# A change to a kernel

A Trainium2 kernel in Tile. Each change is traced through the code before it is run; then its result is given, and at the end why.

## The inputs

From the reference program:

~~~python
D_MODEL = 1024
BATCH = 1
SEQ = 256
DEPTH = 2
N_MEM = 256
EPS = 1e-6
ROPE_THETA = 10000.0
Q_BLOCK = 128
HY_CH = D_MODEL // 2
HY_ORDER = 2
HY_EMB = 33
HY_BANDS = (HY_EMB - 1) // 2
HY_FFN = 64
HY_FAST_PCT = 0.3
HY_SLOW_PCT = 1.5
HY_TARGET = 1e-2
MLA_HEADS = 8
MLA_NOPE = 64
MLA_ROPE = 32
MLA_V = 64
MLA_QK = MLA_NOPE + MLA_ROPE
MLA_Q_RANK = D_MODEL // 4
MLA_KV_RANK = D_MODEL // 8
IN_EVEN = (HY_ORDER + 1) * HY_CH + MLA_Q_RANK + MLA_KV_RANK + MLA_ROPE
MIX_EVEN = HY_CH + MLA_HEADS * MLA_V
DIFF_HEADS = 8
DIFF_HD = D_MODEL // DIFF_HEADS // 2
SUBLN_EPS = 1e-5
X_HEADS = 4
X_HD = D_MODEL // X_HEADS
D_FF = 4 * D_MODEL
N_EVEN = (DEPTH + 1) // 2
N_ODD = DEPTH // 2
kernel_name = "hybrid_hyena_mla_diffattn_encoder"
~~~

The reference program's inputs, by name, type and shape:

~~~text
x: float32 [1, 256, 1024]
mem: float32 [1, 256, 1024]
ev_w_in: float32 [1, 1024, 1952]
ev_conv_w: float32 [1, 3, 1536]
ev_conv_b: float32 [1, 1536]
hy_w1: float32 [1, 33, 64]
hy_b1: float32 [1, 64]
hy_w2: float32 [1, 64, 64]
hy_b2: float32 [1, 64]
hy_w3: float32 [1, 64, 2048]
hy_freq: float32 [1, 64]
hy_skip: float32 [1, 2, 512]
mla_q_norm: float32 [1, 256]
mla_w_uq: float32 [1, 256, 768]
mla_kv_norm: float32 [1, 128]
mla_w_ukv: float32 [1, 128, 1024]
ev_w_out: float32 [1, 1024, 1024]
od_w_qkv: float32 [1, 1024, 3072]
dif_lq1: float32 [1, 64]
dif_lk1: float32 [1, 64]
dif_lq2: float32 [1, 64]
dif_lk2: float32 [1, 64]
dif_subln: float32 [1, 128]
od_w_out: float32 [1, 1024, 1024]
norm_mix: float32 [2, 1024]
norm_cross: float32 [2, 1024]
norm_mlp: float32 [2, 1024]
xa_wq: float32 [2, 1024, 1024]
xa_wkv: float32 [2, 1024, 2048]
xa_wo: float32 [2, 1024, 1024]
mlp_up: float32 [2, 1024, 4096]
mlp_down: float32 [2, 4096, 1024]
mem_norm: float32 [1024]
final_norm: float32 [1024]
~~~

## The kernel

This version passes the check below. Parts that the changes do not touch are left out, as marked.

~~~python
import math
from contextlib import ExitStack
import numpy as np
import concourse.bass as bass
import concourse.tile as tile
from concourse import mybir
from concourse._compat import with_exitstack
F32 = mybir.dt.float32
BF16 = mybir.dt.bfloat16
F32R = mybir.dt.float32r
AF = mybir.ActivationFunctionType
ALU = mybir.AluOpType
AX = mybir.AxisListType
P = 128
D = 1024
EPS = 1e-6
# ... lines 17 to 21 left out
C2 = float(np.float32(TWO_PI - C1))
C3 = float(np.float32(TWO_PI - C1 - C2))
PI_LO = 3.1415925
@with_exitstack
def tile_encoder(ctx: ExitStack, tc: tile.TileContext, a: dict, out: bass.AP):
    nc = tc.nc
    PSUM = bass.MemoryType.PSUM
    count = [0]
    def T(pool, shape, dt, tag, **kw):
        count[0] += 1
        return pool.tile(shape, dt, tag=tag, name=f"{tag}_{count[0]}", **kw)
    def pool(name, stack=ctx, **kw):
        return stack.enter_context(tc.tile_pool(name=name, bufs=1, **kw))
    cst = pool("cst")
    ps = pool("ps", space=PSUM)
    cur = {}
# ... lines 38 to 63 stand in the diff
    def split(hi, lo, src):
        nc.scalar.copy(hi, src)
        nc.vector.tensor_tensor(lo, src, hi.bitcast(F32), op=ALU.subtract)
    def mm3(o, l, r, first, last):
        (lh, ll), (rh, rl) = l, r
        nc.tensor.matmul(o, lh, rh, start=first, stop=False)
# ... lines 70 to 76 stand in the diff
        for t in range(2):
            nc.sync.dma_start(dst[t], xv[t])
    def const(p_, name, shape, src=None):
# ... lines 80 to 145 stand in the diff
        for k in range(nk):
            for t in range(2):
                sl = (slice(None), k0 + k, slice(t * P, (t + 1) * P))
                mm3(banks[t][:, :n], (hh[sl], hl[sl]), (wh[:, k, :], wl[:, k, :]),
                    first and k == 0, last and k == nk - 1)
# ... lines 151 to 160 stand in the diff
                    kk = 4 * i + k
                    mm3(bank[:, c * 256:(c + 1) * 256], (wh[sl], wl[sl]), (hh[:, kk, :], hl[:, kk, :]),
                        kk == 0 and c == 0, kk == 7 and c == 1)
# ... lines 164 to 203 stand in the diff
            nc.vector.scalar_tensor_tensor(y, k, -c, y, op0=ALU.mult, op1=ALU.add)
# ... lines 205 to 301 stand in the diff
    CM, SM = rope[:, :, 0:32], rope[:, :, 32:64]
    for t in range(2):
        ln = t2()
        ssq = col(2)
        nc.scalar.activation(ln[:, :256], lat[t][:, :256], AF.Square, accum_out=ssq[:, 0:1])
        nc.scalar.activation(ln[:, 256:384], lat[t][:, 256:384], AF.Square, accum_out=ssq[:, 1:2])
        rq = rstd_of(ssq[:, 0:1], 1, 256, EPS)
        rk = rstd_of(ssq[:, 1:2], 1, 128, EPS)
        nc.vector.scalar_tensor_tensor(ln[:, :256], lat[t][:, :256], rq, gq[:, :256], op0=ALU.mult, op1=ALU.mult)
        nc.vector.scalar_tensor_tensor(ln[:, 256:384], lat[t][:, 256:384], rk, gq[:, 256:], op0=ALU.mult, op1=ALU.mult)
        kp = T(ep, [P, 96], F32, "kp", bufs=2)
        nc.gpsimd.memset(kp[:, :64], 0.0)
        kr = lat[t][:, 384:416]
        tmp = T(ep, [P, 32], F32, "kptmp", bufs=2)
        nc.vector.tensor_tensor(tmp[:, :16], kr[:, 16:], SM[:, t, :16], op=ALU.mult)
# ... lines 317 to 323 stand in the diff
        sl = (slice(None), slice(0, 3), slice(t * P, (t + 1) * P))
# ... lines 325 to 367 stand in the diff
        cb = CM[:, t, :].unsqueeze(1).to_broadcast([P, 8, 32])
        nc.vector.tensor_tensor(tmp[:, :, :16], qp[:, :, 16:], SM[:, t, :16].unsqueeze(1).to_broadcast([P, 8, 16]), op=ALU.mult)
        nc.vector.tensor_tensor(tmp[:, :, 16:], qp[:, :, :16], SM[:, t, 16:].unsqueeze(1).to_broadcast([P, 8, 16]), op=ALU.mult)
# ... lines 371 to 394 stand in the diff
                nc.tensor.transpose(b[:96, c * 256 + t * P:c * 256 + (t + 1) * P], qsb[t][:, hd * 96:(hd + 1) * 96], ident)
# ... lines 396 to 408 stand in the diff
        r0 = 64 * (hd % 2)
        for m in range(2):
# ... lines 411 to 509 stand in the diff
            ul = T(mp, [P, 4, 256], F32R, "ul", bufs=2)
            for j in range(2):
                b = wk()
                proj_w(h, a["mlp_up"][l, 2 * f + j], b)
                r, sq = t2(), t2()
                nc.scalar.activation(r, b, AF.Relu)
                nc.vector.tensor_tensor(sq, r, r, op=ALU.mult)
# ... lines 517 to 541 stand in the diff
    ls = T(op, [P, 2], F32, "ls")
    nc.vector.reduce_sum(ls, lp, axis=AX.X)
    le = T(op, [P, 2], F32, "le")
    nc.scalar.activation(le, ls, AF.Exp)
    nlam = T(op, [P, 1], F32, "nlam")
# ... lines 547 to 565 stand in the diff
        for t in range(2):
# ... lines 567 to 577 stand in the diff
    def od_head(j, c):
        q, k = qkT[0, j], qkT[1, j]
        av = t2()
        a3 = v3(av, 2)
        es_, rs = [], []
        for m in range(2):
            b = wk()
            r0 = 64 * m
# ... lines 586 to 592 stand in the diff
        nc.vector.tensor_scalar(nr, rs[1], nlam, None, op0=ALU.mult)
        for t in range(2):
            nc.vector.tensor_scalar(es_[0][:, t, :], es_[0][:, t, :], rs[0][:, t:t + 1], None, op0=ALU.mult)
            nc.vector.scalar_tensor_tensor(a3[:, t, :], es_[1][:, t, :], nr[:, t:t + 1], es_[0][:, t, :],
# ... lines 597 to 603 stand in the diff
            for m in range(2):
                nc.tensor.matmul(ob[:, t * P:(t + 1) * P], aT[:, m, t * P:(t + 1) * P], vo[j][:, m, c * P:(c + 1) * P],
                                 start=m == 0, stop=m == 1)
            nc.scalar.activation(on[:, t, :], ob[:, t * P:(t + 1) * P], AF.Square, accum_out=ssq[:, t:t + 1])
        r = rstd_of(ssq, 2, P, SUBLN_EPS)
        for t in range(2):
            nc.vector.tensor_scalar(on[:, t, :], ob[:, t * P:(t + 1) * P], r[:, t:t + 1], None, op0=ALU.mult)
            nc.tensor.transpose(ob[:, 256 + t * P:256 + (t + 1) * P], on[:, t, :], ident)
        hd = 4 * j + c
        nc.scalar.activation(cat[0][:, hd, :], ob[:, 256:], AF.Identity, bias=zero, scale=gsub)
        nc.vector.scalar_tensor_tensor(cat[1][:, hd, :], ob[:, 256:], gsub, cat[0][:, hd, :].bitcast(F32),
# ... lines 615 to 645 stand in the diff
    t = np.linspace(0.0, 1.0, 256, dtype=f)[:, None]
    w = f(2.0 * math.pi / 256) * np.arange(256, dtype=f)[:, None]
    bands = np.linspace(1e-4, 15, 16, dtype=f)[None, :]
    feats = np.concatenate([t, np.cos(bands * w), -np.sin(bands * w)], axis=-1).astype(f)
    deltas = np.linspace(math.log(1e-2) / 1.5, math.log(1e-2) / 0.3, 512, dtype=f)
    win = np.exp(-t * np.abs(deltas)[None, :]).astype(f)
    ropes = []
    for dim in (32, 64):
        inv = f(10000.0) ** (-np.arange(0, dim, 2, dtype=f) / f(dim))
        ang = np.arange(256, dtype=f)[:, None] * inv[None, :].astype(f)
        c, s = np.cos(ang), np.sin(ang)
        ropes += [np.concatenate([c, c], 1), np.concatenate([-s, s], 1)]
    rope = np.concatenate(ropes, 1)[tok].reshape(2, P, 192).transpose(1, 0, 2)
    th = np.pi * (np.arange(128, dtype=np.float64) + 0.5) / 256.0
    e, o = tok[:128].astype(np.float64), tok[128:].astype(np.float64)
# ... lines 661 to 663 left out
    dft = np.stack(mats, axis=1)
    c = {
        "c_ident": np.eye(P),
        "c_feats": feats[tok].T,
        "c_win": win[tok].reshape(2, P, 512).transpose(1, 0, 2),
        "c_rope": rope,
        "c_dft": dft,
    }
    return {k: np.ascontiguousarray(v, dtype=f) for k, v in c.items()}
def _layout(i):
    def cols256(w):
        n = w.shape[-1] // 256
        return w.reshape(2, 4, P, n, 256).transpose(3, 0, 2, 1, 4).reshape(n, 2, P, 1024)
    def cols512(w):
        n = w.shape[-1] // 512
        return w.reshape(4, 2, P, n, 512).transpose(3, 0, 2, 1, 4).reshape(n, 4, P, 1024)
    def rows(w):
        return w.reshape(-1, P, 1024)
# ... lines 682 to 687 stand in the diff
        "mem": i["mem"][0],
        "w_hy": cols256(w_in[:, :1536]),
        "w_lat": w_in[:, 1536:].reshape(4, 2, P, 416).transpose(0, 2, 1, 3).reshape(4, P, 832),
        "conv": conv.reshape(4, 12, P).transpose(2, 0, 1),
        "hy_w1": i["hy_w1"][0],
        "hy_w2": i["hy_w2"][0],
        "hy_w3": i["hy_w3"][0],
        "hy_fb": np.stack([i["hy_b1"][0], i["hy_b2"][0], i["hy_freq"][0]], axis=1),
        "hy_skip": i["hy_skip"],
        "mla_q_norm": i["mla_q_norm"][0],
        "mla_kv_norm": i["mla_kv_norm"][0],
        "w_uq": i["mla_w_uq"][0].reshape(2, P, 768),
        "w_ukv": i["mla_w_ukv"][0],
        "w_out_ev": rows(i["ev_w_out"][0]),
        "od_w_qkv": cols512(i["od_w_qkv"][0]),
# ... lines 703 to 718 stand in the diff
    return {k: np.ascontiguousarray(v) for k, v in d.items()}
def kernel(**inputs):
    import concourse.bacc as _bacc
    from concourse.bass_utils import run_bass_kernel_spmd as _run
    data = _layout({k: np.asarray(v) for k, v in inputs.items()})
    data.update(_constants())
    nc = _bacc.Bacc("TRN2", target_bir_lowering=False, num_devices=1)
    arrays, aps = {}, {}
    for name, arr in data.items():
        arrays[f"in_{name}_dram"] = arr
        aps[name] = nc.dram_tensor(f"in_{name}_dram", arr.shape, mybir.dt.from_np(arr.dtype), kind="ExternalInput").ap()
    o = nc.dram_tensor("out_0_dram", (256, D), F32, kind="ExternalOutput").ap()
    with tile.TileContext(nc) as tc:
# ... lines 732 to 734 left out
~~~

## The check

Each version is built for the chip and then run in the instruction-level simulator with its race detector on. The run must end, and the outputs must be finite and agree with the reference within bounds. A version can fail by a data race, a semaphore race, a deadlock, NaN or inf, wrong values, a read of memory that it has not written, or a refusal by the build. The simulator fills memory that was never written with NaN and refuses most reads of bytes that still belong to an earlier tile. Tile gives a tile its slot at its first write; tiles of one tag take their slots in the order in which the code first writes them, while other ready work may be reordered; a deadlock over slots is found when the kernel is built.

## Change 1, to the kernel above

~~~diff
--- before.py
+++ after.py
@@ -38,26 +38,29 @@
     def phase(stack, raw, w, n8, n4, n2):
         cur.update(wp=pool("wp", stack, reuse_waits="tile"), ring=pool("ring", stack, reuse_waits="tile"),
                    raw=raw, w=w, n8=n8, n4=n4, n2=n2)
-    def acc():
-        return T(ps, [P, 512], F32, "acc", bufs=4)
+    def hb():
+        return T(ps, [P, 512], F32, "h", bufs=4)
     def wk():
-        return T(ps, [P, 512], F32, "wk", bufs=2)
+        return T(ps, [P, 512], F32, "b", bufs=3)
     def fl():
-        return T(ps, [P, 512], F32, "fl", bufs=2)
+        return T(ps, [P, 512], F32, "f", bufs=1)
     def t8(dt=F32):
         return T(cur["ring"], [P, 2048], dt, "t8", bufs=cur["n8"])
     def t4(dt=F32):
         return T(cur["ring"], [P, 1024], dt, "t4", bufs=cur["n4"])
     def t2(n=512):
         return T(cur["ring"], [P, 512], F32, "t2", bufs=cur["n2"])[:, :n]
+    def h2(n=512):
+        return T(ep, [P, 512], F32, "h2", bufs=8)[:, :n]
     def col(n=1):
         return T(cst, [P, n], F32, f"col{n}", bufs=16)
     def v3(t, k):
         return t.rearrange("p (k n) -> p k n", k=k)
-    def weight(src, cols=1024):
-        raw = T(cur["wp"], [P, 1024], F32, "raw", bufs=cur["raw"])[:, :cols]
-        hi = T(cur["wp"], [P, 1024], F32R, "whi", bufs=cur["w"])[:, :cols]
-        lo = T(cur["wp"], [P, 1024], F32R, "wlo", bufs=cur["w"])[:, :cols]
+    def weight(src, cols=1024, side=False):
+        wp_, x, nr, nw = (rp, "f", 1, 2) if side else (cur["wp"], "w", cur["raw"], cur["w"])
+        raw = T(wp_, [P, 1024], F32, x + "raw", bufs=nr)[:, :cols]
+        hi = T(wp_, [P, 1024], F32R, x + "hi", bufs=nw)[:, :cols]
+        lo = T(wp_, [P, 1024], F32R, x + "lo", bufs=nw)[:, :cols]
         nc.sync.dma_start(raw, src)
         split(hi, lo, raw)
         return hi, lo
@@ -70,7 +73,7 @@
         nc.tensor.matmul(o, lh, rl, start=False, stop=False)
         nc.tensor.matmul(o, ll, rh, start=False, stop=last)
     es = ExitStack()
-    phase(es, 4, 4, 2, 4, 10)
+    phase(es, 3, 4, 2, 3, 5)
     ep = pool("ep", es)
     xv = a["x"].rearrange("(m two) d -> two m d", two=2)
     def load_x(dst):
@@ -80,66 +83,56 @@
         t = T(p_, shape, F32, name)
         nc.sync.dma_start(t, a[name] if src is None else src)
         return t
-    def gain(src):
-        g = t4()
-        nc.sync.dma_start(g, src.partition_broadcast(P))
-        return g
+    warm = T(cst, [P, P], F32, "warm")
+    nc.gpsimd.memset(warm, 0.0)
+    wb = wk()
+    for i in range(24):
+        nc.tensor.matmul(wb[:, :P], warm, warm, start=True, stop=True)
     xt = [t4(), t4()]
     load_x(xt)
-    g_mix0 = gain(a["norm_mix"][0])
     ident = const(cst, "c_ident", [P, P])
+    gcol = const(cst, "gcol", [P, 7, 8])
     featsT = const(ep, "c_feats", [33, 256])
     w1 = const(ep, "hy_w1", [33, 64])
     w2 = const(ep, "hy_w2", [64, 64])
     fb = const(ep, "hy_fb", [64, 3])
-    win = v3(t4(), 2)
-    nc.sync.dma_start(win, a["c_win"])
-    w3 = [T(cur["wp"], [P, 1024], F32, "raw", bufs=cur["raw"]) for _ in range(2)]
-    for o in range(2):
-        nc.sync.dma_start(w3[o][:64, :], a["hy_w3"][:, o * 1024:(o + 1) * 1024])
-    dft = const(ep, "c_dft", [P, 10, P])
-    skip = v3(t4(), 2)[0:1]
-    nc.sync.dma_start(skip, a["hy_skip"])
     conv = const(ep, "conv", [P, 4, 12])
-    rope = const(cst, "c_rope", [P, 2, 192])
-    gq = T(ep, [P, 384], F32, "gq")
-    nc.sync.dma_start(gq[:, :256], a["mla_q_norm"].partition_broadcast(P))
-    nc.sync.dma_start(gq[:, 256:], a["mla_kv_norm"].partition_broadcast(P))
-    lamv = const(cst, "dif_l", [P, 4, 64], a["dif_l"].partition_broadcast(P))
-    subln = const(cst, "dif_subln", [P, 1])
-    mhalf = T(cst, [P, 16], F32, "mhalf")
+    mhalf = T(cst, [P, 2], F32, "mhalf")
     nc.gpsimd.memset(mhalf, -0.5)
     zero = T(cst, [P, 1], F32, "zero")
     nc.gpsimd.memset(zero, 0.0)
     junk = T(cst, [P, D], BF16, "junk")
-    CE, SE, CO, SO, NCO, NSO = (dft[:, i, :] for i in range(6))
-    GC = [dft[:, 6, :], dft[:, 8, :]]
-    GS = [dft[:, 7, :], dft[:, 9, :]]
     def rstd_of(ssq, n, dim, eps):
         r = col(n)
         nc.gpsimd.tensor_scalar(r, ssq, 1.0 / dim, eps, op0=ALU.mult, op1=ALU.add)
         r2 = col(n)
         nc.gpsimd.tensor_tensor(r2, r, mhalf[:, :n], op=ALU.pow)
         return r2
-    def norm_t(src, g, dst=None):
-        xn = t4() if dst is None else dst
-        ssq = col()
-        nc.scalar.activation(junk, src, AF.Square, accum_out=ssq)
-        r = rstd_of(ssq, 1, D, EPS)
-        nc.vector.scalar_tensor_tensor(xn, src, r, g, op0=ALU.mult, op1=ALU.mult)
-        return xn
-    def tr_split(xn, hi, lo, t, nk=8):
-        for j in range(0, nk, 4):
+    def tr_split(x, gi, hi, lo, t):
+        for j in range(0, 8, 4):
             b = wk()
             for k in range(4):
-                nc.tensor.transpose(b[:, k * P:(k + 1) * P], xn[:, (j + k) * P:(j + k + 1) * P], ident)
-            sl = (slice(None), slice(j, j + 4), slice(t * P, (t + 1) * P))
-            split(hi[sl], lo[sl], v3(b, 4))
-    def norm_T(g, inplace=False):
+                nc.tensor.transpose(b[:, k * P:(k + 1) * P], x[:, (j + k) * P:(j + k + 1) * P], ident)
+            for k in range(4):
+                sl = (slice(None), j + k, slice(t * P, (t + 1) * P))
+                g = gcol[:, gi, j + k:j + k + 1]
+                src = b[:, k * P:(k + 1) * P]
+                nc.scalar.activation(hi[sl], src, AF.Identity, bias=zero, scale=g)
+                nc.vector.scalar_tensor_tensor(lo[sl], src, g, hi[sl].bitcast(F32), op0=ALU.mult, op1=ALU.subtract)
+    def normed(x, gi, hi, lo, t):
+        ssq = col()
+        nc.scalar.activation(junk, x, AF.Square, accum_out=ssq)
+        r = rstd_of(ssq, 1, D, EPS)
+        nc.vector.tensor_scalar(x, x, r, None, op0=ALU.mult)
+        tr_split(x, gi, hi, lo, t)
+    def gained_T(gi):
         hi, lo = v3(t8(F32R), 8), v3(t8(F32R), 8)
         for t in range(2):
-            tr_split(norm_t(xt[t], g, xt[t] if inplace else None), hi, lo, t)
-        return hi, lo
+            tr_split(xt[t], gi, hi, lo, t)
+        ssq = col(2)
+        for t in range(2):
+            nc.scalar.activation(junk, xt[t], AF.Square, accum_out=ssq[:, t:t + 1])
+        return (hi, lo), ssq
     def proj_x(h, half, k0, nk, n, banks, first, last):
         hh, hl = h
         wh, wl = (v3(z[:, :nk * n], nk) for z in half)
@@ -151,10 +144,10 @@
     def proj_xs(h, src, n, banks):
         for q in range(4):
             proj_x(h, weight(src[q], 2 * n), 2 * q, 2, n, banks, q == 0, q == 3)
-    def proj_w(h, src, bank):
+    def proj_w(h, src, bank, side=False):
         hh, hl = h
         for i in range(2):
-            wh, wl = (v3(z, 4) for z in weight(src[i]))
+            wh, wl = (v3(z, 4) for z in weight(src[i], side=side))
             for c in range(2):
                 for k in range(4):
                     sl = (slice(None), k, slice(c * P, (c + 1) * P))
@@ -164,40 +157,47 @@
     def proj_down(h, hks, src, wks, banks, first, last, by_t=False):
         ws = [weight(src[k]) for k in wks]
         n = len(wks)
-        order = [(i, t) for t in range(2) for i in range(n)] if by_t else [(i, t) for i in range(n) for t in range(2)]
-        for i, t in order:
+        if by_t:
+            order = [(i, t, c) for t in range(2) for c in range(2) for i in range(n)]
+        else:
+            order = [(i, t, c) for i in range(n) for t in range(2) for c in range(2)]
+        for i, t, c in order:
             wh, wl = ws[i]
             sl = (slice(None), hks[i], slice(t * P, (t + 1) * P))
-            for c in range(2):
-                cs = slice(c * 512, (c + 1) * 512)
-                mm3(banks[t][c], (h[0][sl], h[1][sl]), (wh[:, cs], wl[:, cs]), first and i == 0, last and i == n - 1)
-    def residual(banks):
+            cs = slice(c * 512, (c + 1) * 512)
+            mm3(banks[t][c], (h[0][sl], h[1][sl]), (wh[:, cs], wl[:, cs]), first and i == 0, last and i == n - 1)
+    def residual(banks, scale=None):
         for t in range(2):
             for n in range(2):
                 s = xt[t][:, n * 512:(n + 1) * 512]
-                nc.vector.tensor_tensor(s, banks[t][n], s, op=ALU.add)
+                if scale is None:
+                    nc.vector.tensor_tensor(s, banks[t][n], s, op=ALU.add)
+                else:
+                    nc.vector.scalar_tensor_tensor(s, banks[t][n], scale[:, t:t + 1], s, op0=ALU.mult, op1=ALU.add)
     memT = [v3(T(cst, [P, 2048], F32R, f"memT{i}"), 8) for i in range(2)]
-    kTm = T(cst, [P, 8, 256], F32, "kTm")
-    vm = T(cst, [P, 2, D], F32, "vm")
-    def kv_units(l):
-        def ku(u):
-            b = fl()
-            proj_w(memT, a["xa_wk"][l, u], b)
-            nc.scalar.copy(kTm[:, 2 * u:2 * u + 2, :], v3(b, 2))
-        def vu(u):
-            banks = [fl(), fl()]
-            proj_xs(memT, a["xa_wv"][l, u], 512, banks)
-            for t in range(2):
-                nc.scalar.copy(vm[:, t, u * 512:(u + 1) * 512], banks[t])
-        return [lambda u=u: ku(u) for u in range(4)] + [lambda u=u: vu(u) for u in range(2)]
-    units = []
-    def fill(n):
-        for _ in range(min(n, len(units))):
-            units.pop(0)()
+    def mem_k(l, u):
+        b = fl()
+        proj_w(memT, a["xa_wk"][l, u], b, side=True)
+        k = T(rp, [P, 2, 256], F32, "kTm", bufs=3)
+        nc.scalar.copy(k, v3(b, 2))
+        return k
+    def mem_v(l, u):
+        b = fl()
+        for i in range(2):
+            wh, wl = (v3(z, 4) for z in weight(a["xa_wv"][l, u, i], side=True))
+            for k in range(4):
+                kk = 4 * i + k
+                for t in range(2):
+                    sl = (slice(None), kk, slice(t * P, (t + 1) * P))
+                    mm3(b[:, t * 256:(t + 1) * 256], (memT[0][sl], memT[1][sl]), (wh[:, k, :], wl[:, k, :]),
+                        kk == 0 and t == 0, kk == 7 and t == 1)
+        v = T(rp, [P, 2, 256], F32, "vm", bufs=3)
+        nc.scalar.copy(v, v3(b, 2))
+        return v
     def sin_of(b, bias, dst):
-        y = t2(256)[:64]
+        y = h2(256)[:64]
         nc.vector.tensor_scalar(y, b, bias, fb[:, 2:3], op0=ALU.add, op1=ALU.mult)
-        k = t2(256)[:64]
+        k = h2(256)[:64]
         nc.vector.tensor_scalar(k, y, 1.0 / TWO_PI, MAGIC, op0=ALU.mult, op1=ALU.add)
         nc.vector.tensor_scalar(k, k, MAGIC, None, op0=ALU.subtract)
         for c in (C1, C2, C3):
@@ -205,97 +205,152 @@
         nc.vector.tensor_scalar(y, y, PI_LO, -PI_LO, op0=ALU.min, op1=ALU.max)
         nc.scalar.activation(dst, y, AF.Sin)
     KF = []
-    def filters():
-        aT = v3(t2(), 2)[:64]
-        b = fl()
+    aT = T(ep, [64, 2, 256], F32, "aT")
+    def filter_features():
+        b = hb()
         nc.tensor.matmul(b[:64, :256], w1, featsT, start=True, stop=True)
         sin_of(b[:64, :256], fb[:, 0:1], aT[:, 0, :])
-        b = fl()
+        b = hb()
         nc.tensor.matmul(b[:64, :256], w2, aT[:, 0, :], start=True, stop=True)
         sin_of(b[:64, :256], fb[:, 1:2], aT[:, 1, :])
-        for o in range(2):
-            sd = []
-            for j in range(2):
-                hw = []
-                for d in range(2):
-                    b = fl()
-                    nc.tensor.matmul(b, aT[:, 1, j * P:(j + 1) * P], w3[o][:64, d * 512:(d + 1) * 512],
-                                     start=True, stop=True)
-                    w = t2()
-                    nc.vector.tensor_tensor(w, b, win[:, j, :], op=ALU.mult)
-                    hw.append(w)
-                if j == 0:
-                    nc.vector.memset(hw[1][0:1, :], 0.0)
-                s, d = t2(), t2()
-                nc.vector.tensor_tensor(s, hw[0], hw[1], op=ALU.add)
-                nc.vector.tensor_tensor(d, hw[0], hw[1], op=ALU.subtract)
-                if j == 0:
-                    nc.vector.tensor_tensor(s[0:1, :], s[0:1, :], skip[:, o, :], op=ALU.add)
-                sd.append((s, d))
-            ks = []
-            for i, (me, mo) in enumerate(((CE, CO), (SE, SO), (CE, NCO), (SE, NSO))):
-                b = acc()
-                nc.tensor.matmul(b, me, sd[0][i % 2], start=True, stop=False)
-                nc.tensor.matmul(b, mo, sd[1][i % 2], start=False, stop=True)
-                k = T(ep, [P, 512], F32, f"kf{o}{i}")
-                nc.scalar.copy(k, b)
-                ks.append(k)
-            KF.append(ks)
+    def filters(o):
+        w3 = t4()[:64]
+        nc.sync.dma_start(w3, a["hy_w3"][:, o * 1024:(o + 1) * 1024])
+        sd = []
+        for j in range(2):
+            hw = []
+            for d in range(2):
+                b = hb()
+                nc.tensor.matmul(b, aT[:, 1, j * P:(j + 1) * P], w3[:, d * 512:(d + 1) * 512], start=True, stop=True)
+                w = h2()
+                nc.vector.tensor_tensor(w, b, win[:, j, :], op=ALU.mult)
+                hw.append(w)
+            if j == 0:
+                nc.vector.memset(hw[1][0:1, :], 0.0)
+            d = h2()
+            nc.vector.tensor_tensor(d, hw[0], hw[1], op=ALU.subtract)
+            s = hw[0]
+            nc.vector.tensor_tensor(s, s, hw[1], op=ALU.add)
+            if j == 0:
+                nc.vector.tensor_tensor(s[0:1, :], s[0:1, :], skip[o], op=ALU.add)
+            sd.append((s, d))
+        ks = []
+        for i, (me, mo) in enumerate(((CE, CO), (SE, SO), (CE, NCO), (SE, NSO))):
+            b = hb()
+            nc.tensor.matmul(b, me, sd[0][i % 2], start=True, stop=False)
+            nc.tensor.matmul(b, mo, sd[1][i % 2], start=False, stop=True)
+            k = T(ep, [P, 512], F32, f"kf{o}{i}")
+            nc.scalar.copy(k, b)
+            ks.append(k)
+        KF.append(ks)
     def spectrum(o, z):
         kuc, kus, kvc, kvs = KF[o]
-        f = []
-        for me, mo in ((CE, CO), (SE, SO), (CE, NCO), (SE, NSO)):
-            b = acc()
-            nc.tensor.matmul(b, me, z[0], start=True, stop=False)
-            nc.tensor.matmul(b, mo, z[1], start=False, stop=True)
-            f.append(b)
-        def prod(c, s, kc, ks):
+        pq = []
+        for mo, kc, ks in (((CO, SO), kuc, kus), ((NCO, NSO), kvc, kvs)):
+            f = []
+            for i in range(2):
+                b = hb()
+                nc.tensor.matmul(b, (CE, SE)[i], z[0], start=True, stop=False)
+                nc.tensor.matmul(b, mo[i], z[1], start=False, stop=True)
+                f.append(b)
             m = []
-            for x, y in ((c, kc), (s, ks), (c, ks), (s, kc)):
-                r = t2()
+            for x, y in ((f[0], kc), (f[1], ks), (f[0], ks), (f[1], kc)):
+                r = h2()
                 nc.vector.tensor_tensor(r, x, y, op=ALU.mult)
                 m.append(r)
             nc.vector.tensor_tensor(m[0], m[0], m[1], op=ALU.subtract)
             nc.vector.tensor_tensor(m[2], m[2], m[3], op=ALU.add)
-            return m[0], m[2]
-        pc, qs = prod(f[0], f[1], kuc, kus), prod(f[2], f[3], kvc, kvs)
-        ys = []
-        for op in (ALU.add, ALU.subtract):
-            y = []
-            for p_, q_ in zip(pc, qs):
-                r = t2()
-                nc.vector.tensor_tensor(r, p_, q_, op=op)
-                y.append(r)
-            ys.append(y)
-        return ys
-    def softmax_e(sc, nmap, w=256):
-        s3 = sc.rearrange("p (m k) -> p m k", k=w)
-        nm = col(nmap)
+            pq.append(m)
+        (pc, ec, ps_, es_), (qc, _, qs, _) = pq
+        nc.vector.tensor_tensor(ec, pc, qc, op=ALU.add)
+        nc.vector.tensor_tensor(es_, ps_, qs, op=ALU.add)
+        nc.vector.tensor_tensor(pc, pc, qc, op=ALU.subtract)
+        nc.vector.tensor_tensor(ps_, ps_, qs, op=ALU.subtract)
+        return (ec, es_), (pc, ps_)
+    def softmax_e(sc, scale=None):
+        s3 = v3(sc, 2)
+        nm = col(2)
         nc.vector.reduce_max(nm, s3, axis=AX.X, negate=True)
-        e = t2()
-        e3 = e.rearrange("p (m k) -> p m k", k=w)
-        su = col(nmap)
-        for m in range(nmap):
-            nc.scalar.activation(e3[:, m, :], s3[:, m, :], AF.Exp, bias=nm[:, m:m + 1], accum_out=su[:, m:m + 1])
-        r = col(nmap)
+        if scale is not None:
+            nc.vector.tensor_tensor(nm, nm, scale, op=ALU.mult)
+        e3 = v3(t2(), 2)
+        su = col(2)
+        for m in range(2):
+            nc.scalar.activation(e3[:, m, :], s3[:, m, :], AF.Exp, bias=nm[:, m:m + 1],
+                                 scale=1.0 if scale is None else scale[:, m:m + 1], accum_out=su[:, m:m + 1])
+        r = col(2)
         nc.vector.reciprocal(r, su)
         return e3, r
+    def softmax(sc, scale=None):
+        e3, r = softmax_e(sc, scale)
+        for t in range(2):
+            nc.vector.tensor_scalar(e3[:, t, :], e3[:, t, :], r[:, t:t + 1], None, op0=ALU.mult)
+        return e3
     def transposed(p3, dst):
-        b = fl()
-        b3 = v3(b, 2)
+        b3 = v3(wk(), 2)
         for t in range(2):
             for m in range(2):
                 nc.tensor.transpose(b3[:, m, t * P:(t + 1) * P], p3[:, t, m * P:(m + 1) * P], ident)
         nc.scalar.copy(dst, b3)
-    h = norm_T(g_mix0, True)
-    filters()
-    g_mem = gain(a["mem_norm"])
+    h = v3(t8(F32R), 8), v3(t8(F32R), 8)
     for t in range(2):
-        m = t4()
-        nc.sync.dma_start(m, a["mem"][t * P:(t + 1) * P, :])
-        tr_split(norm_t(m, g_mem, m), memT[0], memT[1], t)
-    units += kv_units(0)
-    lat = [acc(), acc()]
+        normed(xt[t], 0, h[0], h[1], t)
+    filter_features()
+    hyS = {}
+    def hy_chunk(u):
+        if u % 2 == 0:
+            hyS[u // 2] = T(ep, [P, 4, 256], F32, "hy", bufs=3)
+        b = wk()
+        proj_w(h, a["w_hy"][u], b)
+        for c in range(2):
+            ct = 2 * u + c
+            src = b[:, c * 256:(c + 1) * 256]
+            y = hyS[ct // 4][:, ct % 4, :]
+            w = [conv[:, j, ct:ct + 1] for j in range(4)]
+            nc.scalar.activation(y, src, AF.Identity, bias=w[3], scale=w[1])
+            e, o, ye, yo = src[:, :P], src[:, P:], y[:, :P], y[:, P:]
+            for dst, s, wt in ((ye, o, w[2]), (yo, e, w[0]), (ye[:, 1:], o[:, :P - 1], w[0]), (yo[:, :P - 1], e[:, 1:], w[2])):
+                nc.vector.scalar_tensor_tensor(dst, s, wt, dst, op0=ALU.mult, op1=ALU.add)
+    def tok_major(y):
+        r = []
+        for t in range(2):
+            b = hb()
+            for c in range(4):
+                nc.tensor.transpose(b[:, c * P:(c + 1) * P], y[:, c, t * P:(t + 1) * P], ident)
+            z = T(ep, [P, 512], F32, "z", bufs=4)
+            nc.scalar.copy(z, b)
+            r.append(z)
+        return r
+    hy_chunk(0)
+    hy_chunk(1)
+    win = v3(t4(), 2)
+    nc.sync.dma_start(win, a["c_win"])
+    dft = const(ep, "c_dft", [P, 10, P])
+    CE, SE, CO, SO, NCO, NSO = (dft[:, i, :] for i in range(6))
+    GC = [dft[:, 6, :], dft[:, 8, :]]
+    GS = [dft[:, 7, :], dft[:, 9, :]]
+    skip = [h2()[0:1] for _ in range(2)]
+    for o in range(2):
+        nc.sync.dma_start(skip[o], a["hy_skip"][:, o, :])
+    filters(0)
+    filters(1)
+    z0 = tok_major(hyS[0])
+    hy_chunk(2)
+    hy_chunk(3)
+    x1 = tok_major(hyS[1])
+    ys = spectrum(0, z0)
+    z1 = []
+    for t in range(2):
+        b = hb()
+        nc.tensor.matmul(b, GC[t], ys[t][0], start=True, stop=False)
+        nc.tensor.matmul(b, GS[t], ys[t][1], start=False, stop=True)
+        nc.vector.tensor_tensor(x1[t], b, x1[t], op=ALU.mult)
+        z1.append(x1[t])
+    rope = const(cst, "c_rope", [P, 2, 192])
+    gq = T(ep, [P, 384], F32, "gq")
+    nc.sync.dma_start(gq[:, :256], a["mla_q_norm"].partition_broadcast(P))
+    nc.sync.dma_start(gq[:, 256:], a["mla_kv_norm"].partition_broadcast(P))
+    lat = [wk(), wk()]
     proj_xs(h, a["w_lat"], 416, lat)
     latT = [T(ep, [P, 3, 256], F32R, f"latT{i}") for i in range(2)]
     kT = T(ep, [P, 8, 256], F32, "q8", bufs=2)
@@ -317,7 +372,7 @@
         nc.vector.tensor_tensor(tmp[:, 16:], kr[:, :16], SM[:, t, 16:], op=ALU.mult)
         nc.vector.tensor_tensor(kp[:, 64:], kr, CM[:, t, :], op=ALU.mult)
         nc.vector.tensor_tensor(kp[:, 64:], kp[:, 64:], tmp, op=ALU.add)
-        b = fl()
+        b = wk()
         for k in range(3):
             nc.tensor.transpose(b[:, k * P:(k + 1) * P], ln[:, k * P:(k + 1) * P], ident)
         nc.tensor.transpose(b[:96, 384:], kp, ident)
@@ -325,43 +380,16 @@
         split(latT[0][sl], latT[1][sl], v3(b[:, :384], 3))
         nc.scalar.copy(kT[64:96, :, t * P:(t + 1) * P],
                        b[64:96, 384:].unsqueeze(1).to_broadcast([32, 8, P]))
-    hyS = {}
-    def hy_chunk(u):
-        if u % 2 == 0:
-            hyS[u // 2] = v3(t4(), 4) if u < 4 else T(ep, [P, 4, 256], F32, "hy2")
-        b = wk()
-        proj_w(h, a["w_hy"][u], b)
-        for c in range(2):
-            ct = 2 * u + c
-            src = b[:, c * 256:(c + 1) * 256]
-            y = hyS[ct // 4][:, ct % 4, :]
-            w = [conv[:, j, ct:ct + 1] for j in range(4)]
-            nc.scalar.activation(y, src, AF.Identity, bias=w[3], scale=w[1])
-            e, o, ye, yo = src[:, :P], src[:, P:], y[:, :P], y[:, P:]
-            for dst, s, wt in ((ye, o, w[2]), (yo, e, w[0]), (ye[:, 1:], o[:, :P - 1], w[0]), (yo[:, :P - 1], e[:, 1:], w[2])):
-                nc.vector.scalar_tensor_tensor(dst, s, wt, dst, op0=ALU.mult, op1=ALU.add)
-    def tok_major(y, dst):
-        r = []
-        for t in range(2):
-            b = fl()
-            for c in range(4):
-                nc.tensor.transpose(b[:, c * P:(c + 1) * P], y[:, c, t * P:(t + 1) * P], ident)
-            z = dst[:, t, :]
-            nc.scalar.copy(z, b)
-            r.append(z)
-        return r
-    qsb = [t4()[:, :768] for t in range(2)]
-    banks = [[acc(), acc()] for t in range(2)]
-    for i in range(2):
-        half = weight(a["w_uq"][i], 768)
-        for t in range(2):
-            sl = (slice(None), i, slice(t * P, (t + 1) * P))
-            for n, (c0, c1) in enumerate(((0, 384), (384, 768))):
-                mm3(banks[t][n][:, :384], (latT[0][sl], latT[1][sl]), (half[0][:, c0:c1], half[1][:, c0:c1]),
-                    i == 0, i == 1)
+    qsb = [T(ep, [P, 768], F32, "qsb", bufs=2) for t in range(2)]
+    wq_ = [weight(a["w_uq"][i], 768) for i in range(2)]
     for t in range(2):
         for n in range(2):
-            nc.scalar.mul(qsb[t][:, n * 384:(n + 1) * 384], banks[t][n][:, :384], 96 ** -0.5)
+            b = wk()
+            cs = slice(n * 384, (n + 1) * 384)
+            for i in range(2):
+                sl = (slice(None), i, slice(t * P, (t + 1) * P))
+                mm3(b[:, :384], (latT[0][sl], latT[1][sl]), (wq_[i][0][:, cs], wq_[i][1][:, cs]), i == 0, i == 1)
+            nc.scalar.mul(qsb[t][:, cs], b[:, :384], 96 ** -0.5)
         q3 = qsb[t].rearrange("p (h d) -> p h d", d=96)
         qp = q3[:, :, 64:96]
         tmp = t2(256).rearrange("p (h d) -> p h d", d=32)
@@ -371,24 +399,22 @@
         nc.vector.tensor_tensor(qp, qp, cb, op=ALU.mult)
         nc.vector.tensor_tensor(qp, qp, tmp, op=ALU.add)
     vl = [T(ep, [P, 512], F32, f"vl{t}") for t in range(2)]
-    half = weight(a["w_ukv"])
-    wh, wl = half
-    if True:
-        for u in range(4):
-            b = fl()
-            for c in range(2):
-                sl = (slice(None), slice((2 * u + c) * P, (2 * u + c) * P + 64))
-                mm3(b[:64, c * 256:(c + 1) * 256], (wh[sl], wl[sl]), (latT[0][:, 2, :], latT[1][:, 2, :]), True, True)
-            nc.scalar.copy(kT[:64, 2 * u:2 * u + 2, :], v3(b[:64, :], 2))
-        for t in range(2):
-            b = fl()
-            sl = (slice(None), 2, slice(t * P, (t + 1) * P))
-            wv = [z.rearrange("p (h d) -> p h d", d=P)[:, :, 64:] for z in half]
-            mm3(b, (latT[0][sl], latT[1][sl]), wv, True, True)
-            nc.scalar.copy(vl[t], b)
+    wh, wl = weight(a["w_ukv"])
+    for u in range(4):
+        b = wk()
+        for c in range(2):
+            sl = (slice(None), slice((2 * u + c) * P, (2 * u + c) * P + 64))
+            mm3(b[:64, c * 256:(c + 1) * 256], (wh[sl], wl[sl]), (latT[0][:, 2, :], latT[1][:, 2, :]), True, True)
+        nc.scalar.copy(kT[:64, 2 * u:2 * u + 2, :], v3(b[:64, :], 2))
+    for t in range(2):
+        b = wk()
+        sl = (slice(None), 2, slice(t * P, (t + 1) * P))
+        wv = [z.rearrange("p (h d) -> p h d", d=P)[:, :, 64:] for z in (wh, wl)]
+        mm3(b, (latT[0][sl], latT[1][sl]), wv, True, True)
+        nc.scalar.copy(vl[t], b)
     qT = T(ep, [P, 8, 256], F32, "q8", bufs=2)
     for u in range(4):
-        b = fl()
+        b = wk()
         for c in range(2):
             for t in range(2):
                 hd = 2 * u + c
@@ -396,13 +422,10 @@
         nc.scalar.copy(qT[:96, 2 * u:2 * u + 2, :], v3(b[:96, :], 2))
     catm = [T(ep, [P, 4, 256], F32R, f"catm{i}") for i in range(2)]
     def mla_scores(hd):
-        b = fl()
+        b = wk()
         for t in range(2):
             nc.tensor.matmul(b[:, t * 256:(t + 1) * 256], qT[:96, hd, t * P:(t + 1) * P], kT[:96, hd, :], start=True, stop=True)
-        e3, r = softmax_e(b, 2)
-        for t in range(2):
-            nc.vector.tensor_scalar(e3[:, t, :], e3[:, t, :], r[:, t:t + 1], None, op0=ALU.mult)
-        return e3
+        return softmax(b)
     def mla_out(hd, e3, ob):
         pT = v3(t2(), 2)
         transposed(e3, pT)
@@ -411,99 +434,92 @@
             nc.tensor.matmul(ob[r0:r0 + 64, :256], vl[m][:, hd * 64:(hd + 1) * 64], pT[:, m, :], start=m == 0, stop=m == 1)
     def mla_pair(u):
         es_ = [mla_scores(2 * u + c) for c in range(2)]
-        ob = fl()
+        ob = wk()
         for c in range(2):
             mla_out(2 * u + c, es_[c], ob)
         split(catm[0][:, u, :], catm[1][:, u, :], ob[:, :256])
+    ys = spectrum(1, z1)
     for u in range(4):
-        hy_chunk(u)
         mla_pair(u)
-    zx = [T(ep, [P, 4, 512], F32, "q8", bufs=2) for _ in range(2)]
-    z0 = tok_major(hyS[0], zx[0][:, 0:2, :])
-    x1 = tok_major(hyS[1], zx[0][:, 2:4, :])
-    ys = spectrum(0, z0)
-    z1 = []
+        if u < 2:
+            hy_chunk(4 + u)
     for t in range(2):
-        b = wk()
-        nc.tensor.matmul(b, GC[t], ys[t][0], start=True, stop=False)
-        nc.tensor.matmul(b, GS[t], ys[t][1], start=False, stop=True)
-        z = zx[1][:, t, :]
-        nc.vector.tensor_tensor(z, b, x1[t], op=ALU.mult)
-        z1.append(z)
-    hy_chunk(4)
-    hy_chunk(5)
-    fill(2)
-    ys = spectrum(1, z1)
-    fill(4)
+        m = t4()
+        nc.sync.dma_start(m, a["mem"][t * P:(t + 1) * P, :])
+        normed(m, 6, memT[0], memT[1], t)
     cat = [v3(t8(F32R), 8) for _ in range(2)]
     for u in range(2):
-        b = wk()
+        b = hb()
         b4 = b.rearrange("p (c t n) -> p c t n", c=2, t=2)
         for c in range(2):
             cs = slice((2 * u + c) * P, (2 * u + c + 1) * P)
             for t in range(2):
                 nc.tensor.matmul(b4[:, c, t, :], ys[t][0][:, cs], GC[t], start=True, stop=False)
                 nc.tensor.matmul(b4[:, c, t, :], ys[t][1][:, cs], GS[t], start=False, stop=True)
-        z = v3(t2(), 2)
+        z = v3(h2(), 2)
         nc.vector.tensor_tensor(z, v3(b, 2), hyS[2][:, 2 * u:2 * u + 2, :], op=ALU.mult)
         split(cat[0][:, 2 * u:2 * u + 2, :], cat[1][:, 2 * u:2 * u + 2, :], z)
-    banks = [[acc(), acc()] for t in range(2)]
+    banks = [[hb(), hb()] for t in range(2)]
     proj_down(catm, (0, 1, 2, 3), a["w_out_ev"], (4, 5, 6, 7), banks, True, False)
     proj_down(cat, (0, 1), a["w_out_ev"], (0, 1), banks, False, False)
     proj_down(cat, (2, 3), a["w_out_ev"], (2, 3), banks, False, True, by_t=True)
     es.close()
-    phase(ctx, 6, 5, 4, 4, 12)
+    phase(ctx, 4, 6, 4, 1, 12)
     rp = pool("rp", reuse_waits="tile")
     xt = [T(rp, [P, D], F32, f"x{t}") for t in range(2)]
     load_x(xt)
     residual(banks)
-    def cross(l, g):
-        h = norm_T(g)
-        fill(2)
+    def cross(l):
+        h, ssq = gained_T(2 + l)
+        rs = rstd_of(ssq, 2, D, EPS)
+        sc = col(2)
+        nc.vector.tensor_scalar(sc, rs, 256 ** -0.5, None, op0=ALU.mult)
         cat = (v3(t8(F32R), 8), v3(t8(F32R), 8))
         e3s = {}
         def front(hd):
-            b = wk()
+            b = hb()
             proj_w(h, a["xa_wq"][l, hd], b)
             qT = v3(t2(), 2)
-            nc.scalar.mul(qT, v3(b, 2), 256 ** -0.5)
+            nc.scalar.copy(qT, v3(b, 2))
+            kT = mem_k(l, hd)
             s = wk()
             for t in range(2):
                 for c in range(2):
-                    nc.tensor.matmul(s[:, t * 256:(t + 1) * 256], qT[:, c, t * P:(t + 1) * P], kTm[:, 2 * hd + c, :],
+                    nc.tensor.matmul(s[:, t * 256:(t + 1) * 256], qT[:, c, t * P:(t + 1) * P], kT[:, c, :],
                                      start=c == 0, stop=c == 1)
-            e3, r = softmax_e(s, 2)
-            for t in range(2):
-                nc.vector.tensor_scalar(e3[:, t, :], e3[:, t, :], r[:, t:t + 1], None, op0=ALU.mult)
-            e3s[hd] = e3
+            e3s[hd] = softmax(s, sc)
         def back(hd):
+            v = mem_v(l, hd)
             pT = v3(t2(), 2)
             transposed(e3s.pop(hd), pT)
-            ob = fl()
+            ob = wk()
             for c in range(2):
                 for m in range(2):
-                    nc.tensor.matmul(ob[:, c * 256:(c + 1) * 256], vm[:, m, (2 * hd + c) * P:(2 * hd + c + 1) * P],
+                    nc.tensor.matmul(ob[:, c * 256:(c + 1) * 256], v[:, m, c * P:(c + 1) * P],
                                      pT[:, m, :], start=m == 0, stop=m == 1)
             split(cat[0][:, 2 * hd:2 * hd + 2, :], cat[1][:, 2 * hd:2 * hd + 2, :], v3(ob, 2))
-        banks = [[acc(), acc()] for t in range(2)]
-        def wo(hd):
-            ks = (2 * hd, 2 * hd + 1)
-            proj_down(cat, ks, a["xa_wo"][l], ks, banks, hd == 0, hd == 3, by_t=hd == 3)
         front(0)
         for hd in range(1, 4):
             front(hd)
             back(hd - 1)
+        banks = [[hb(), hb()] for t in range(2)]
+        def wo(hd):
+            ks = (2 * hd, 2 * hd + 1)
+            proj_down(cat, ks, a["xa_wo"][l], ks, banks, hd == 0, hd == 3, by_t=hd == 3)
         wo(0)
+        wo(1)
         back(3)
-        for hd in range(1, 4):
-            wo(hd)
+        wo(2)
+        wo(3)
         residual(banks)
-    def mlp(l, g):
-        h = norm_T(g)
-        fill(2)
+    def mlp(l):
+        h, ssq = gained_T(4 + l)
+        r2 = col(2)
+        nc.vector.tensor_scalar(r2, ssq, 1.0 / D, EPS, op0=ALU.mult, op1=ALU.add)
+        nc.vector.reciprocal(r2, r2)
         ms = ExitStack()
         mp = pool("mp", ms, reuse_waits="tile")
-        banks = [[acc(), acc()] for t in range(2)]
+        banks = [[hb(), hb()] for t in range(2)]
         NB = 8
         def up(f):
             uh = T(mp, [P, 4, 256], F32R, "uh", bufs=2)
@@ -517,25 +533,23 @@
                 split(uh[:, 2 * j:2 * j + 2, :], ul[:, 2 * j:2 * j + 2, :], v3(sq, 2))
             return uh, ul
         def down(f, u):
-            for i in range(2):
-                ks = (2 * i, 2 * i + 1)
-                proj_down(u, ks, a["mlp_down"][l], [4 * f + k for k in ks], banks, f == 0 and i == 0,
-                          f == NB - 1 and i == 1, by_t=f == NB - 1 and i == 1)
+            end = f == NB - 1
+            for ks in ([(0, 1, 2, 3)] if end else [(0, 1), (2, 3)]):
+                proj_down(u, ks, a["mlp_down"][l], [4 * f + k for k in ks], banks, f == 0 and ks[0] == 0, end, by_t=end)
         prev = up(0)
         for f in range(1, NB):
             u = up(f)
             down(f - 1, prev)
             prev = u
         down(NB - 1, prev)
-        residual(banks)
+        residual(banks, r2)
         ms.close()
-    cross(0, gain(a["norm_cross"][0]))
-    units += kv_units(1)
-    g = gain(a["norm_mlp"][0])
-    mlp(0, g)
-    g = gain(a["norm_mix"][1])
+    cross(0)
+    mlp(0)
     os_ = ExitStack()
     op = pool("op", os_, reuse_waits="tile")
+    lamv = const(op, "dif_l", [P, 4, 64], a["dif_l"].partition_broadcast(P))
+    subln = const(op, "dif_subln", [P, 1])
     lp = T(op, [P, 2, 64], F32, "lp")
     lv = lamv.rearrange("p (a b) d -> p a b d", b=2)
     nc.vector.tensor_tensor(lp, lv[:, :, 0, :], lv[:, :, 1, :], op=ALU.mult)
@@ -547,19 +561,18 @@
     nc.vector.tensor_scalar(nlam, le[:, 1:2], le[:, 0:1], LAM_INIT, op0=ALU.subtract, op1=ALU.subtract)
     gsub = T(op, [P, 1], F32, "gsub")
     nc.vector.tensor_scalar(gsub, subln, 1.0 - LAM_INIT, None, op0=ALU.mult)
-    h = norm_T(g)
-    fill(2)
+    h, ssq = gained_T(1)
+    rs = rstd_of(ssq, 2, D, EPS)
     cat = (v3(t8(F32R), 8), v3(t8(F32R), 8))
     CD, SD = rope[:, :, 64:128], rope[:, :, 128:192]
-    banks_o = [[acc(), acc()] for t in range(2)]
     vo = [T(op, [P, 2, 512], F32, f"vo{j}") for j in range(2)]
     qkT = {}
     def qkv(j, part):
-        banks = [wk(), wk()]
+        banks = [hb(), hb()]
         proj_xs(h, a["od_w_qkv"][2 * part + j], 512, banks)
         if part == 2:
             for t in range(2):
-                nc.scalar.copy(vo[j][:, t, :], banks[t])
+                nc.scalar.activation(vo[j][:, t, :], banks[t], AF.Identity, bias=zero, scale=rs[:, t:t + 1])
             return
         dT = T(op, [P, 4, 256], F32, f"qkT{part}", bufs=2)
         qkT[part, j] = dT
@@ -567,11 +580,15 @@
             src = banks[t].rearrange("p (h d) -> p h d", d=64)
             r, tmp = t2(), t2()
             r3, m3 = (z.rearrange("p (h d) -> p h d", d=64) for z in (r, tmp))
-            nc.vector.tensor_tensor(m3[:, :, :32], src[:, :, 32:], SD[:, t, :32].unsqueeze(1).to_broadcast([P, 8, 32]), op=ALU.mult)
-            nc.vector.tensor_tensor(m3[:, :, 32:], src[:, :, :32], SD[:, t, 32:].unsqueeze(1).to_broadcast([P, 8, 32]), op=ALU.mult)
-            nc.vector.tensor_tensor(r3, src, CD[:, t, :].unsqueeze(1).to_broadcast([P, 8, 64]), op=ALU.mult)
+            rt = rs[:, t:t + 1]
+            def turned(dst, s_, tab):
+                tab = tab.unsqueeze(1).to_broadcast([P, 8, tab.shape[-1]])
+                nc.vector.scalar_tensor_tensor(dst, s_, rt, tab, op0=ALU.mult, op1=ALU.mult)
+            turned(m3[:, :, :32], src[:, :, 32:], SD[:, t, :32])
+            turned(m3[:, :, 32:], src[:, :, :32], SD[:, t, 32:])
+            turned(r3, src, CD[:, t, :])
             nc.vector.tensor_tensor(r, r, tmp, op=ALU.add)
-            b = fl()
+            b = wk()
             for c in range(4):
                 nc.tensor.transpose(b[:, c * P:(c + 1) * P], r[:, c * P:(c + 1) * P], ident)
             nc.scalar.mul(dT[:, :, t * P:(t + 1) * P], v3(b, 4), 64 ** -0.5 if part == 0 else 1.0)
@@ -586,7 +603,7 @@
             for t in range(2):
                 nc.tensor.matmul(b[:, t * 256:(t + 1) * 256], q[r0:r0 + 64, c, t * P:(t + 1) * P], k[r0:r0 + 64, c, :],
                                  start=True, stop=True)
-            e3, r = softmax_e(b, 2)
+            e3, r = softmax_e(b)
             es_.append(e3)
             rs.append(r)
         nr = col(2)
@@ -597,7 +614,7 @@
                                            op0=ALU.mult, op1=ALU.add)
         aT = v3(t2(), 2)
         transposed(a3, aT)
-        ob = fl()
+        ob = wk()
         ssq = col(2)
         on = v3(t2(256), 2)
         for t in range(2):
@@ -615,31 +632,40 @@
                                        op0=ALU.mult, op1=ALU.subtract)
     def od_out(kc):
         ks = (2 * kc, 2 * kc + 1)
-        proj_down(cat, ks, a["od_w_out"], ks, banks_o, kc == 0, kc == 3, by_t=kc == 3)
+        proj_down(cat, ks, a["od_w_out"], ks, banks_o[0], kc == 0, kc == 3, by_t=kc == 3)
+    banks_o = []
     for part in range(3):
         qkv(0, part)
     for part in range(3):
         qkv(1, part)
         od_head(0, part)
     od_head(0, 3)
-    fill(1)
     od_head(1, 0)
+    od_head(1, 1)
+    banks_o.append([[hb(), hb()] for t in range(2)])
     od_out(0)
-    od_head(1, 1)
+    od_head(1, 2)
     od_out(1)
-    od_head(1, 2)
     od_head(1, 3)
     od_out(2)
     od_out(3)
-    residual(banks_o)
+    residual(banks_o[0])
     os_.close()
-    fill(9)
-    cross(1, gain(a["norm_cross"][1]))
-    mlp(1, gain(a["norm_mlp"][1]))
-    g = gain(a["final_norm"])
+    cross(1)
+    mlp(1)
+    fp = pool("fp", reuse_waits="tile")
+    g = T(fp, [P, D], F32, "gfin")
+    nc.sync.dma_start(g, a["final_norm"].partition_broadcast(P))
     od = out.rearrange("(m two) d -> two m d", two=2)
     for t in range(2):
-        nc.sync.dma_start(od[t], norm_t(xt[t], g))
+        ssq = col()
+        nc.scalar.activation(junk, xt[t], AF.Square, accum_out=ssq)
+        r = rstd_of(ssq, 1, D, EPS)
+        for n in range(2):
+            cs = slice(n * 512, (n + 1) * 512)
+            y = t2()
+            nc.vector.scalar_tensor_tensor(y, xt[t][:, cs], r, g[:, cs], op0=ALU.mult, op1=ALU.mult)
+            nc.sync.dma_start(od[t][:, cs], y)
 def _constants():
     f = np.float32
     tok = np.concatenate([np.arange(0, 256, 2), np.arange(1, 256, 2)])
@@ -682,6 +708,7 @@
     def both(fn, w):
         return np.stack([fn(w[0]), fn(w[1])])
     w_in = i["ev_w_in"][0]
+    gains = np.concatenate([i["norm_mix"], i["norm_cross"], i["norm_mlp"], i["mem_norm"][None]], 0)
     conv = np.concatenate([i["ev_conv_w"][0], i["ev_conv_b"][0][None]], 0)
     d = {
         "x": i["x"][0],
@@ -703,16 +730,13 @@
         "dif_l": np.stack([i["dif_lq1"][0], i["dif_lk1"][0], i["dif_lq2"][0], i["dif_lk2"][0]]),
         "dif_subln": i["dif_subln"][0][:, None],
         "od_w_out": rows(i["od_w_out"][0]),
-        "norm_mix": i["norm_mix"],
-        "norm_cross": i["norm_cross"],
-        "norm_mlp": i["norm_mlp"],
+        "gcol": gains.reshape(7, 8, P).transpose(2, 0, 1),
         "xa_wq": both(cols256, i["xa_wq"]),
         "xa_wk": both(cols256, i["xa_wkv"][:, :, :1024]),
-        "xa_wv": both(cols512, i["xa_wkv"][:, :, 1024:]),
+        "xa_wv": both(cols256, i["xa_wkv"][:, :, 1024:]),
         "xa_wo": both(rows, i["xa_wo"]),
         "mlp_up": both(cols256, i["mlp_up"]),
         "mlp_down": both(rows, i["mlp_down"]),
-        "mem_norm": i["mem_norm"],
         "final_norm": i["final_norm"],
     }
     d["hy_skip"] = d["hy_skip"].reshape(1, 2, 512)
~~~

### Trace

1. The hunks, in the diff's order.
- PSUM tags `acc`/`wk`/`fl` (4+2+2) become `h`/`b`/`f` (4+3+1). New ring `h2` (8 slots, pool `ep`). `weight` gains `side` (pool `rp`, tags `fraw`, `fhi`, `flo`).
- `phase` counts change. Warm-up matmuls are added. `gain` goes; `gcol` [P,7,8] comes in.
- `tr_split`, `normed`, `gained_T`: the gain is applied after the transpose; the row scale is applied later.
- `proj_down` order and the `residual` scale change.
- `kv_units`/`fill` are replaced by per-head `mem_k`, `mem_v`.
- `filters` and `spectrum` are rewritten with in-place results, `softmax_e` with an optional `scale`; the Hyena section moves earlier.
- `cross`, `mlp`, `qkv`, the od order and the final norm change. `_layout` gets `gcol`, and `xa_wv` as `cols256`.

2. PSUM: 4+3+1 = 8 tiles of [P,512] F32, 2 KiB each, exactly the 8 banks. `warm` is memset before 24 matmuls write `wb[:, :P]`; nobody reads `wb`, so its slot frees after the last one.

3. Does phase 1 fit?
- `cst`: ident 512, gcol 224, warm 512, mhalf and zero 64, junk 2048, col1 and col2 at 16×32 each 1024, memT 16384, rope 1536 = 22304.
- `wp`: 3×4096 + 8×4096 = 45056. `ring`: 16384 + 12288 + 10240 = 38912.
- `ep`: feats, w1, w2, fb, dft, conv 6880; gq 1536; h2 16384; aT 2048; kf 16384; hy 12288; z 8192; latT 6144; q8 16384; kp and kptmp 1024; qsb 6144; vl 4096; catm 8192 = 105696.
- Total 211968, against about 212,800 (about 208 KiB; the Trainium skill's SBUF page: 224 active less 16 scratch). It fits by about 850.

4. Does phase 2 fit?
- `cst` 22304; `wp` 16384 + 49152 = 65536; `ring` t8 32768 + t2 24576 = 57344 (no `t4()` is called there).
- `rp`: x 8192, side weights 4096 + 8192 + 8192, kTm 6144, vm 6144 = 40960. Sum 186144.
- `mp` adds 16384. `op` adds lamv 1024, subln 32, lp 512, four small 128, vo 8192, qkT 16384 = 26272, giving 212416.
- That is about 400 under the limit. The old phase 2 comes to 211712 by the same count, so the rise is 704 bytes. It fits, narrowly.

5. Can `h2` jam, since `skip[1]` is held across `filters(0)`? Allocations: `filter_features` takes 1–4, `skip` 5 and 6, `filters(0)` 7–12, `filters(1)` from 13. Under strict rotation number 14 would want `skip[1]`'s slot, while the read of `skip[1]` depends on 14. Allocation is however from a free pool. The old code confirms it: its `aT` was t2 number 1 of 10, number 11 came while `aT` was still needed, and strict rotation would have blocked there. Live at 15: `skip[1]`, 13, 14, 15 and at most four `sd` tiles of `filters(0)`, i.e. 8, and those four free after matmuls that depend on none of the newer tiles. No jam.

6. `spectrum` takes 4 `r` tiles per trip, 8 in all, all live in `pq`. Earlier `sd` tiles free once their matmuls end. For `spectrum(1)` the first result's `ys` tiles are read by the `GC`/`GS` matmuls for `z1`, issued earlier. Values: `ec = pc + qc` reuses `m[1]`, already consumed by `m[0] - m[1]`; `pc - qc` comes after the add. The result is (sum, sum), (difference, difference), as before. After it 4 stay live, and the two `z` tiles fit.

7. `filters` in place: `d = hw[0] - hw[1]` is issued before `s` overwrites `hw[0]`; row 0 of `hw[1]` is cleared before both. `z` has four slots for `z0` and `x1`; `z1` overwrites `x1` in place. `hy` has three tiles for three groups.

8. Tag `b`, 3 slots: `lat` holds two and the loop's `b` at t=0 takes the third. At t=1 the next waits for `lat[0]`, whose readers all belong to t=0. In `mla_pair`, `ob` is first written after the first `transposed` bank; with the second transposed bank two are live. No cycle.

9. Tag `h`: in `cross`, `front(3)`'s bank is read by `scalar.copy` before the four `banks` are first written; afterwards only `b` and `f` are used. In od, `banks_o` is made after all `qkv`. In the Hyena tail the four banks follow two released `b` tiles and are read by `residual(banks)` after `es.close()`, before any other `hb()`.

10. Tag `t4`, 3 slots: xt0, xt1, win, then `w3` twice and `m` twice. xt frees after `tr_split`; win frees after `filters(1)`. `t8`, 2 slots: `h` lasts to `hy_chunk(5)`, and `cat` is first written after it. `whi`, 4 slots: `proj_down(catm...)` takes exactly 4. In phase 2 the last `down` takes 4 of 6.

11. Gains: `gains.reshape(7, 8, P).transpose(2, 0, 1)` gives [p, gi, k] = gain[k·128+p], matching the transposed chunk `j + k`. Rows: mix 0,1; cross 2,3; mlp 4,5; mem 6. Calls use 0, 6, `2 + l`, `4 + l`, and 1 for od. All match.

12. Deferred scaling.
- Cross: the scores carry the raw query row; `sc = rs/16` is positive, so exp(sc·s − sc·max) is right, with `nm * scale` and `scale[:, m:m + 1]` per token half.
- MLP: relu² gives rs², and `r2 = 1/(mean + EPS)` scales the linear down-projection inside `residual`.
- od: v is scaled by `rs[:, t:t + 1]`; q and k as (src·rt)·tab. `od_head`'s `rs` is local to that function, so `qkv` still sees the norm. Each VectorE instruction has at most one PSUM tensor input, and any scalar it takes from a tile is [P,1].

13. `mem_v` shares one bank for t=0 and t=1 with `kk == 0 and t == 0` as the only start. The PSUM page says a start clears the whole bank's bits and a later matmul without it overwrites where the bit is clear. So columns 256–511 are overwritten at kk=0, t=1, then accumulated. `cols256` yields [4,2,P,1024], matching `a["xa_wv"][l, u, i]`. `v[:, m, c * P:...]` is head-local, correct for a 256-wide head. `rp` is bound before the first `cross`, and `memT` is written by `normed(m, 6, ...)` before that.

14. `proj_down` by_t order t, c, i: each bank gets first at i=0 and last at i=n−1. `wo(0), wo(1), back(3)` read only `cat` heads 0 to 2, already split. In `down` the final trip passes `last` True with all four ks; earlier trips pass False.

15. Final norm: `gfin` is in a pool opened after `os_` and `ms` close; each `y` is a whole [P,512] tile sent to `od[t][:, cs]`. `mhalf` is [P,2] and every `rstd_of` uses n of 1 or 2. `col2` has 16 slots, and few are long-lived (`sc`, `rs`, `r2`).

16. Weighing: no fault was found. The riskiest item is space: 212416 of about 212,800 bytes in the od phase, closed by step 4. The riskiest new access is the `h2` ring with `skip[1]` held, closed by free-pool allocation in step 5. The forecast is a pass, with a build refusal over space as the main doubt.

Verdict before the run: it passes the check (chance of passing: 84 in 100).

### Result

The version passed the check.

## Why change 1 passed

A near version deadlocked:

~~~text
DeadlockException: Deadlock detected!
Tile h_489_2589 (needed by I-2590, InstMatmult from kernel.py::498) is waiting for a slot of tag 'h' of pool 'ps' (bufs=4); all of that tag's slots are held by h_463_2443, h_464_2444, h_465_2445, h_466_2446.
Tile whi_538_2879 (needed by I-2882, InstTensorCopy from kernel.py::68) is waiting for a slot of tag 'whi' of pool 'wp' (bufs=6); all of that tag's slots are held by whi_497_2633, whi_500_2639, whi_518_2743, whi_521_2773, whi_527_2810, whi_530_2840.
[cut]
~~~

From that version to this one:

~~~diff
--- before.py
+++ after.py
@@ -493,5 +493,5 @@
             pT = v3(t2(), 2)
             transposed(e3s.pop(hd), pT)
-            ob = hb()
+            ob = wk()
             for c in range(2):
                 for m in range(2):
@@ -615,5 +615,5 @@
         aT = v3(t2(), 2)
         transposed(a3, aT)
-        ob = hb()
+        ob = wk()
         ssq = col(2)
         on = v3(t2(256), 2)
~~~

In `cross`, `banks = [[hb(), hb()] for t in range(2)]` takes all four slots of tag `h`. They stay held until `residual(banks)`, which follows `wo(3)`. Between them stands `back(3)`, whose `split` writes head 3 of `cat`, which `wo(3)` reads. So `back(3)` must finish without a fifth `h` tile. The line `ob = wk()` keeps this right: it draws on tag `b`, whose three slots are recycled inside the heads. `front(3)` has already given its `hb()` bank back to the ring.

The near version has `ob = hb()` there. Its message shows `h_489_2589`, needed by a matmul, waiting while `h_463_2443` to `h_466_2446` hold all four slots; by the printed name counts these are the four of `banks`, and `h_489` is the `ob` of `back(3)`. The wait is circular: `ob` needs a slot, `banks` frees only after `wo(3)`, and `wo(3)` needs `back(3)`. The `whi` wait is likely a consequence: by the printed name counts `whi_497` and `whi_500` fit the two weights of `wo(3)`, stuck behind it.

`od_head` has the same shape: `banks_o` holds four `h` slots while `od_head(1, 2)` and `od_head(1, 3)` still run, so its `ob = wk()` is needed as well; a version with only that line wrong is not run. The rule, from the message and the code: a tag's slots cannot all be held by an accumulation that waits for another tile of that tag.

On a chip. No chip run of this version is shown, and a pass in the simulator leaves that open.

The trace in hindsight. The forecast was right. Step 9 decided it: after the four `banks` are first written in `cross`, "only `b` and `f` are used"; it did not spell out that `back(3)` runs while they are held.

Step 14 is false: "read only `cat` heads 0 to 2". `wo(0)` and `wo(1)` read chunks 0 to 3, heads 0 and 1; `back(3)` reads no earlier head of `cat` and writes head 3.

Step 5 is false: "its `aT` was t2 number 1 of 10". By first write `y` and `k` precede it, so it was third, and strict rotation would clash at number 13, not 11; its inference stands.

Step 1 is false of `normed` where it says "the row scale is applied later": `normed` multiplies `x` by `r` before it calls `tr_split`, and only `gained_T` leaves the row scale for later.

The result settles the space doubts of steps 3 and 4 and the `h2` doubt of step 5 for the build.

To carry over. When a change regroups PSUM tags, check for each accumulation that holds every slot of a tag whether any work it still waits for, such as a late head's output bank, first writes another tile of that tag.
